# Transposing the attention and retention value tiles with vector block transposes and SBUF-to-SBUF DMA instead of TensorE

A Trainium2 kernel in Tile, reviewed for correctness before it was run.

## The reference

~~~python
import math
import jax, jax.numpy as jnp
from jax import lax
import numpy as np
D_MODEL = 1024
BATCH = 1
SEQ = 512
DEPTH = 2
N_META = 16
MIX_WIDTH = D_MODEL
FOX_WIDTH = MIX_WIDTH // 2
RET_WIDTH = MIX_WIDTH - FOX_WIDTH
FOX_HEAD_DIM = 64
FOX_HEADS = FOX_WIDTH // FOX_HEAD_DIM
RET_HEADS = 4
RET_HEAD_DIM = RET_WIDTH // RET_HEADS
D_FF = -(-8 * D_MODEL // (3 * 256)) * 256
BLOCK_Q = 128
RET_CHUNK = 128
ROPE_BASE = 10000.0
EPS = 1e-6
FGATE_BIAS_MEAN = 3.0
RET_LOG_GAMMA = tuple(math.log(1.0 - 2.0 ** (-5 - h)) for h in range(RET_HEADS))
IN_SIZES = (FOX_WIDTH, FOX_WIDTH, FOX_WIDTH, FOX_HEADS, RET_WIDTH, RET_WIDTH, RET_WIDTH, RET_WIDTH)
IN_COLS = sum(IN_SIZES)
SPLIT_POINTS = tuple(int(v) for v in np.cumsum(IN_SIZES)[:-1])
kernel_name = "hymba_fox_retnet_hybrid"
def rmsnorm(x, g):
    x32 = x.astype(jnp.float32)
    y = x32 * lax.rsqrt(jnp.mean(x32 * x32, axis=-1, keepdims=True) + EPS)
    return (y * g.astype(jnp.float32)).astype(x.dtype)
def rotate(x, cos, sin):
    half = x.shape[-1] // 2
    x1, x2 = x[..., :half], x[..., half:]
    c = cos[None, :, None, :].astype(x.dtype)
    s = sin[None, :, None, :].astype(x.dtype)
    return jnp.concatenate([x1 * c - x2 * s, x1 * s + x2 * c], axis=-1)
def fox_attention(q, k, v, logf):
    B, L, H, Dh = q.shape
    scale = Dh ** -0.5
    c = jnp.cumsum(logf, axis=1).transpose(0, 2, 1)
    qh = q.transpose(0, 2, 1, 3)
    kh = k.transpose(0, 2, 1, 3)
    vh = v.transpose(0, 2, 1, 3)
    pos = jnp.arange(L)
    def attend(q_blk, c_q, q_pos, k_, v_, c_k, k_pos):
        s = jnp.einsum('bhqd,bhkd->bhqk', q_blk, k_).astype(jnp.float32) * scale
        s = s + c_q[..., :, None] - c_k[..., None, :]
        s = jnp.where(k_pos[None, :] <= q_pos[:, None], s, -jnp.inf)
        p = jax.nn.softmax(s, axis=-1)
        return jnp.einsum('bhqk,bhkd->bhqd', p.astype(v_.dtype), v_)
    meta_out = attend(qh[:, :, :N_META], c[:, :, :N_META], pos[:N_META],
                      kh[:, :, :N_META], vh[:, :, :N_META], c[:, :, :N_META], pos[:N_META])
    n_blk = (L - N_META) // BLOCK_Q
    q_real = qh[:, :, N_META:].reshape(B, H, n_blk, BLOCK_Q, Dh).transpose(2, 0, 1, 3, 4)
    c_real = c[:, :, N_META:].reshape(B, H, n_blk, BLOCK_Q).transpose(2, 0, 1, 3)
    pos_real = pos[N_META:].reshape(n_blk, BLOCK_Q)
    real_out = lax.map(lambda a: attend(a[0], a[1], a[2], kh, vh, c, pos),
                       (q_real, c_real, pos_real))
    real_out = real_out.transpose(1, 2, 0, 3, 4).reshape(B, H, L - N_META, Dh)
    out = jnp.concatenate([meta_out, real_out], axis=2)
    return out.transpose(0, 2, 1, 3)
def retention_chunkwise(q, k, v):
    B, L, H, Dh = q.shape
    log_g = jnp.array(RET_LOG_GAMMA, dtype=jnp.float32)
    def intra(qc, kc, vc, n):
        idx = jnp.arange(n)
        diff = idx[:, None] - idx[None, :]
        dec = jnp.where(diff >= 0,
                        jnp.exp(jnp.maximum(diff, 0)[None].astype(jnp.float32) * log_g[:, None, None]),
                        0.0)
        s = jnp.einsum('bnhd,bmhd->bhnm', qc, kc).astype(jnp.float32) * dec
        return jnp.einsum('bhnm,bmhd->bnhd', s, vc.astype(jnp.float32))
    qm, km, vm = q[:, :N_META], k[:, :N_META], v[:, :N_META]
    o_meta = intra(qm, km, vm, N_META)
    m_idx = jnp.arange(N_META, dtype=jnp.float32)
    k_dec_meta = jnp.exp((N_META - 1 - m_idx)[:, None] * log_g[None, :])
    state0 = jnp.einsum('bmhd,bmhe->bhde', km.astype(jnp.float32) * k_dec_meta[None, :, :, None],
                        vm.astype(jnp.float32))
    C = RET_CHUNK
    n_chunks = (L - N_META) // C
    j_idx = jnp.arange(C, dtype=jnp.float32)
    q_dec = jnp.exp((j_idx + 1.0)[:, None] * log_g[None, :])[None, :, :, None]
    k_dec = jnp.exp((C - 1.0 - j_idx)[:, None] * log_g[None, :])[None, :, :, None]
    chunk_dec = jnp.exp(C * log_g)[None, :, None, None]
    def to_chunks(t):
        return t[:, N_META:].reshape(B, n_chunks, C, H, Dh).transpose(1, 0, 2, 3, 4)
    def step(state, xs):
        qc, kc, vc = xs
        o = intra(qc, kc, vc, C) + jnp.einsum('bjhd,bhde->bjhe', qc.astype(jnp.float32) * q_dec, state)
        state = chunk_dec * state + jnp.einsum('bjhd,bjhe->bhde', kc.astype(jnp.float32) * k_dec,
                                               vc.astype(jnp.float32))
        return state, o
    _, o_real = lax.scan(step, state0, (to_chunks(q), to_chunks(k), to_chunks(v)))
    o_real = o_real.transpose(1, 0, 2, 3, 4).reshape(B, L - N_META, H, Dh)
    return jnp.concatenate([o_meta, o_real], axis=1)
def head_groupnorm(o, g):
    mu = jnp.mean(o, axis=-1, keepdims=True)
    var = jnp.mean(jnp.square(o - mu), axis=-1, keepdims=True)
    y = (o - mu) * lax.rsqrt(var + EPS)
    B, L, H, Dh = o.shape
    return y.reshape(B, L, H * Dh) * g.astype(jnp.float32)
def hybrid_layer(h, attn_norm_g, w_in, b_fgate, ret_gn_g, w_out,
                 ffn_norm_g, w_gate, w_up, w_down, cos, sin):
    B, L, _ = h.shape
    xn = rmsnorm(h, attn_norm_g)
    proj = jnp.einsum('bld,dc->blc', xn, w_in)
    fq, fk, fv, flog, rq, rk, rv, rg = jnp.split(proj, SPLIT_POINTS, axis=-1)
    logf = jax.nn.log_sigmoid(flog.astype(jnp.float32) + b_fgate.astype(jnp.float32))
    fshape = (B, L, FOX_HEADS, FOX_HEAD_DIM)
    fox_out = fox_attention(fq.reshape(fshape), fk.reshape(fshape), fv.reshape(fshape), logf)
    fox_out = fox_out.reshape(B, L, FOX_WIDTH)
    rshape = (B, L, RET_HEADS, RET_HEAD_DIM)
    rq_ = rotate(rq.reshape(rshape), cos, sin)
    rk_ = rotate(rk.reshape(rshape), cos, sin) * (RET_HEAD_DIM ** -0.5)
    ret = retention_chunkwise(rq_, rk_, rv.reshape(rshape))
    ret = head_groupnorm(ret, ret_gn_g).astype(h.dtype)
    ret_out = jax.nn.silu(rg) * ret
    mix = jnp.concatenate([fox_out, ret_out], axis=-1)
    h = h + jnp.einsum('blc,cd->bld', mix, w_out)
    hn = rmsnorm(h, ffn_norm_g)
    ff = jax.nn.silu(jnp.einsum('bld,df->blf', hn, w_gate)) * jnp.einsum('bld,df->blf', hn, w_up)
    return h + jnp.einsum('blf,fd->bld', ff, w_down)
def setup_inputs(seed: int = 0) -> dict:
    key = jax.random.key(seed)
    ks = jax.random.split(key, 12)
    f32 = jnp.float32
    x = jax.random.normal(ks[0], (BATCH, SEQ, D_MODEL), f32)
    meta_tokens = jax.random.normal(ks[1], (N_META, D_MODEL), f32)
    attn_norm = 1.0 + 0.02 * jax.random.normal(ks[2], (DEPTH, D_MODEL), f32)
    w_in = jax.random.normal(ks[3], (DEPTH, D_MODEL, IN_COLS), f32) * D_MODEL ** -0.5
    b_fgate = FGATE_BIAS_MEAN + 0.5 * jax.random.normal(ks[4], (DEPTH, FOX_HEADS), f32)
    ret_gn = 1.0 + 0.02 * jax.random.normal(ks[5], (DEPTH, RET_WIDTH), f32)
    w_out = jax.random.normal(ks[6], (DEPTH, MIX_WIDTH, D_MODEL), f32) * MIX_WIDTH ** -0.5
    ffn_norm = 1.0 + 0.02 * jax.random.normal(ks[7], (DEPTH, D_MODEL), f32)
    w_gate = jax.random.normal(ks[8], (DEPTH, D_MODEL, D_FF), f32) * D_MODEL ** -0.5
    w_up = jax.random.normal(ks[9], (DEPTH, D_MODEL, D_FF), f32) * D_MODEL ** -0.5
    w_down = jax.random.normal(ks[10], (DEPTH, D_FF, D_MODEL), f32) * D_FF ** -0.5
    final_norm = 1.0 + 0.02 * jax.random.normal(ks[11], (D_MODEL,), f32)
    return {"x": x, "meta_tokens": meta_tokens, "attn_norm": attn_norm, "w_in": w_in,
            "b_fgate": b_fgate, "ret_gn": ret_gn, "w_out": w_out, "ffn_norm": ffn_norm,
            "w_gate": w_gate, "w_up": w_up, "w_down": w_down, "final_norm": final_norm}
def reference(x, meta_tokens, attn_norm, w_in, b_fgate, ret_gn, w_out, ffn_norm,
              w_gate, w_up, w_down, final_norm):
    B = x.shape[0]
    meta = jnp.broadcast_to(meta_tokens[None].astype(x.dtype), (B, N_META, D_MODEL))
    h = jnp.concatenate([meta, x], axis=1)
    L = h.shape[1]
    inv_freq = ROPE_BASE ** (-jnp.arange(0, RET_HEAD_DIM, 2, dtype=jnp.float32) / RET_HEAD_DIM)
    ang = jnp.arange(L, dtype=jnp.float32)[:, None] * inv_freq[None, :]
    cos, sin = jnp.cos(ang), jnp.sin(ang)
    for i in range(DEPTH):
        h = hybrid_layer(h, attn_norm[i], w_in[i], b_fgate[i], ret_gn[i], w_out[i],
                         ffn_norm[i], w_gate[i], w_up[i], w_down[i], cos, sin)
    h = rmsnorm(h, final_norm)
    return h[:, N_META:]
_drawn_inputs = setup_inputs
def setup_inputs(seed=0):
    import zlib
    import numpy as np
    out = dict(_drawn_inputs(seed))
    spreads = {}
    factors = {'ret_gn': 4.224, 'ffn_norm': 2.727, 'final_norm': 2.824}
    for name, (base, spread) in spreads.items():
        noise = np.random.default_rng([zlib.crc32(name.encode()), seed]).standard_normal(out[name].shape)
        drawn = base * np.exp(spread * noise) if base else spread * noise
        out[name] = __import__('jax').numpy.asarray(drawn.astype(out[name].dtype))
    for name, factor in factors.items():
        out[name] = (out[name] * factor).astype(out[name].dtype)
    return out
~~~

## The kernel before

This version passed the check below.

Parts that the change does not touch are left out, as marked.

~~~python
import math
from contextlib import ExitStack
import numpy as np
import concourse.bass as bass
import concourse.tile as tile
from concourse import mybir
from concourse._compat import with_exitstack
F32 = mybir.dt.float32
F32R = mybir.dt.float32r
AF = mybir.ActivationFunctionType
ALU = mybir.AluOpType
D = 1024
NK = D // 128
SEQ = 512
META = 16
T = SEQ + META
DEPTH = 2
FH = 8
FP = FH // 2
RH = 4
DFF = 2816
NF = DFF // 128
ROUNDS = ((0, 2), (2, 6), (6, 10), (10, 14), (14, 18), (18, 22))
PLAIN = 2
SEVENTHS = (1, 2, 3, 4)
SEVEN = (0, 1, 2, 3)
HB = NK // 2
EPS = 1e-6
NBLK = SEQ // 128
TP = 128 * (NBLK + 1)
GAMMA = tuple(1.0 - 2.0 ** (-5 - h) for h in range(RH))
NEG = -1.0e30
HALF = T // 2
PSTEP = 416
UP = 1
LEAD = 14
@with_exitstack
def hybrid_kernel(ctx, tc, x_t, w_in, w_fl, w_out, w_gate, w_up, w_down, vecs, b_fg, rope, decay, mask, ident, out_t):
    nc = tc.nc
    const = ctx.enter_context(tc.tile_pool(name="const", bufs=1))
    state = ctx.enter_context(tc.tile_pool(name="state", bufs=1))
    wp = ctx.enter_context(tc.tile_pool(name="wp", bufs=2))
    tmp = ctx.enter_context(tc.tile_pool(name="tmp", bufs=2))
    h = [state.tile([128, T], F32, name=f"h{k}") for k in range(NK)]
    idt = const.tile([128, 128], F32, name="idt")
    msk = const.tile([128, T], F32, name="msk")
    pick = const.tile([32 + FH, FH], F32, name="pick")
    vec = const.tile([128, vecs.shape[1]], F32, name="vec")
    nc.scalar.dma_start(vec, vecs)
    bfg = const.tile([FH, DEPTH], F32, name="bfg")
    ones = const.tile([128, 128], F32R, name="ones")
    nc.vector.memset(ones.bitcast(F32), 1.0)
    wide = tmp.tile([128, T], F32R, name="wide", tag="sg", bufs=1)[:, 0:512]
    nc.vector.memset(wide.bitcast(F32), 1.0)
    epsc = const.tile([128, 1], F32, name="epsc")
    nc.vector.memset(epsc, EPS)
    onec = const.tile([128, 1], F32, name="onec")
# ... lines 58 to 62 left out
    def enter(name, side="left"):
# ... lines 64 to 67 left out
        if name:
            cm = tc.tile_pool(name=name, bufs=1, side=side, reuse_waits="tile")
            phase[side] = name, cm
            phase[name] = cm.__enter__()
    def enter_att(l):
        enter("att")
        enter("fox", "right")
        q_tiles[:] = [phase["fox"].tile([128, T], F32R, name=f"qo{s}") for s in range(2)]
        k_tiles[:] = [phase["fox"].tile([128, T], F32R, name=f"kc{s}") for s in range(2)]
        f_tiles[:] = [phase["fox"].tile([32 + FH, T], F32R, name="fs")]
# ... lines 78 to 82 left out
        p_tiles[:] = [phase["fox"].tile([128, PSTEP * NBLK + 128], F32, name="pr")]
        zero(l, ends(p_tiles[0])[96:128, :, META:2 * META])
        v_tiles[:] = [phase["fox"].tile([128, TP], F32, name=f"pd{i}") for i in range(2)]
        for t in v_tiles:
            zero(l, t[:, T:TP])
        t_tiles[:] = [phase["fox"].tile([128, NBLK + 1, T], F32R, name=f"pt{i}") for i in "hl"]
# ... lines 89 to 92 left out
        pm_tiles[:] = [phase["att"].tile([32, 32], F32, name=f"pm{i}") for i in range(2)] if l == 0 else []
        for t in pm_tiles:
            zero(l, t)
        sum_tiles[:] = [phase["att"].tile([128, NBLK, 32], F32, name="ssum")]
        zero(l, sum_tiles[0])
        end_tiles[:] = [phase["att"].tile([128, META], F32R, name=f"re{i}") for i in range(2)]
# ... lines 99 to 102 left out
    def corners(t):
        return t.rearrange("p j c -> p (j c)").rearrange("p (n c) -> p n c", c=META)[:, ::(T + 128) // META]
    def repeat(vt, c0, n, at):
        nc.scalar.copy(vt[:, at:at + 32 * n].rearrange("p (n c) -> p n c", c=32)[:, :, 0:META],
                       vt[:, c0:c0 + META].unsqueeze(1).broadcast_to([128, n, META]))
# ... lines 108 to 125 left out
    def vcol(c):
        return vec[:, c:c + 1]
    def split(hi, lo, src, pinned=False):
        return [pin(f, pinned).ins for f in (nc.scalar.copy(hi, src), nc.vector.tensor_sub(lo, src, hi.bitcast(F32)))]
    jobs = []
    later = set()
    def fetch(j):
# ... lines 133 to 135 left out
        elif "raw" not in job:
            n = job["src"].shape[1]
            job["raw"] = wp.tile([128, NK, 128], F32, name="raw", tag="raw", bufs=4)
# ... lines 139 to 141 left out
    def slot(i):
        pool, n, size = (phase["ring"], f"f{i - 2}", HB) if i > 1 else (wp, f"{i}", NK)
        return [pool.tile([128, size, 128], F32R, name=p + n, tag=p + n, bufs=1) for p in ("whi", "wlo")]
# ... lines 145 to 179 left out
    def dense_steps(src, parts, pool=False, banks=False, ahead=(1, 4), own=None, wait=None, far=False, after=None):
        j = len(jobs)
        jobs.append({"src": src, "pool": pool, "own": own, "after": after})
        def chunk(k0, k, n, xs, cols, ps, done):
            def go():
# ... lines 185 to 197 left out
                if k == n - 1:
                    done(ps[0]) if wait is None else wait.append((ps[0], done))
                for half, at_step in enumerate(ahead):
                    if k0 + k == at_step:
# ... lines 202 to 228 left out
    def banks(ffn):
# ... lines 230 to 233 left out
        phase["banks"] = cms = [tc.tile_pool(name=n, bufs=k, space=bass.MemoryType.PSUM, reuse_waits="tile") for n, k in (("psd", 2), ("psa", 4))]
# ... lines 235 to 237 left out
    def bank_tile(key, n, i, shape):
# ... lines 239 to 244 left out
        return phase[key].tile([128, *shape], F32, name=tag, tag=tag, bufs=bufs)
# ... lines 246 to 252 left out
    def tt(name, dt=F32):
        tag, bufs = tags[name]
        return tmp.tile([128, T], dt, name=name, tag=tag, bufs=bufs)
    def at(tag, dt=F32R, shape=(128, T), bufs=None):
        return phase["att"].tile(list(shape), dt, name=tag, tag=tag, bufs=bufs)
    def fft(tag, dt=F32R, shape=(128, T), bufs=None):
        return phase["ffn"].tile(list(shape), dt, name=tag, tag=tag, bufs=bufs)
# ... lines 260 to 294 left out
    RSC = -1.0 / (2.0 * D)
    FULL = ((0, HALF), (HALF, T))
    REAL = ((META, T),)
# ... lines 298 to 301 left out
    def scale_split(st, gcol, cols, then=None):
        c = slice(cols[0][0], cols[-1][1])
        st["x"] = []
        for k in range(NK):
            xh = state.tile([128, T], F32R, name=f"xh{k}", tag=f"xh{k}")
            xl = state.tile([128, T], F32R, name=f"xl{k}", tag=f"xl{k}")
# ... lines 308 to 312 left out
            st["x"].append((xh, xl))
            st["ready"] = st["scaled"].ins
            if then and k in then:
                then[k]()
    def squares(st, cols, pinned=False, att=True):
        c = slice(cols[0][0], cols[-1][1])
        acc = tt("ss")
        for k in range(NK):
            if k == 0:
                first = nc.scalar.activation(acc[:, c], h[0][:, c], AF.Square)
                if pinned:
                    tc.keep_in_program_order(first)
            else:
                sq = tt("sq")
                more = nc.scalar.activation(sq[:, c], h[k][:, c], AF.Square)
                if pinned:
                    tc.keep_in_program_order(more)
                with ExitStack() if att else tc.high_priority():
                    nc.vector.tensor_add(acc[:, c], acc[:, c], sq[:, c])
        if pinned:
            st["acc"] = acc
            return
        with ExitStack() if att else tc.high_priority():
            st["parts"] = col_parts(acc, cols)
    def rstd(st, cols, rname="R", pinned=False):
# ... lines 338 to 340 left out
    V_ATTN, V_FFN, V_FIN, V_GN = 0, 2 * NK, 4 * NK, 5 * NK
    ROWS = ((0, 64), (64, 128))
    def load_gates(l, st):
        st["wfr"] = wp.tile([128, NK, FH], F32, name="wfr", tag="wfr", bufs=1)
        nc.sync.dma_start(st["wfr"], w_fl[l])
    def gate_weights(l, st, pinned=False):
        st["wf"] = [at(f"mx{p}2", shape=(128, HB, 128)) for p in "hl"]
        for i, wf in enumerate(st["wf"]):
            nc.gpsimd.memset(wf.bitcast(F32), 0.0)
            split(wf[:, :, 0:FH], wf[:, :, 32:32 + FH], st["wfr"][:, HB * i:HB * i + HB], pinned)
    def forget_gates(l, st):
        if l:
            load_gates(l, st)
            gate_weights(l, st)
        else:
            for t, src in ((bfg, b_fg), (idt, ident), (msk[:, T - 128:T], mask)):
                nc.sync.dma_start(t, src)
            nc.vector.tensor_add(pick, idt[0:32 + FH, 0:FH], idt[0:32 + FH, 32:32 + FH])
        wf = st["wf"]
# ... lines 360 to 367 left out
        for ps, (c0, c1) in zip(psf, FULL):
            with ExitStack() if l else tc.high_priority():
                with ExitStack() if l else tc.issue_after(st["rounding"]):
                    nc.scalar.copy(z2[:, c0:c1], ps[32:32 + FH, 0:c1 - c0])
                nc.vector.tensor_add(z[:, c0:c1], ps[0:FH, 0:c1 - c0], z2[:, c0:c1])
        st["z"] = z
    def forget_sums(l, st):
        z = st["z"]
        z2 = tt("z2")[0:FH]
        with ExitStack() if l else tc.high_priority():
            nc.vector.scalar_tensor_tensor(z, z, RSC, st["R"][0:FH, :], ALU.mult, ALU.mult)
            nc.scalar.activation(z2, z, AF.Abs, bias=bfg[:, l:l + 1])
            nc.scalar.activation(z2, z2, AF.Exp, scale=-1.0)
            nc.scalar.activation(z2, z2, AF.Ln, bias=onec[0:FH])
            nc.vector.tensor_scalar(z, z, bfg[:, l:l + 1], 0.0, ALU.add, ALU.min)
            nc.vector.tensor_tensor_scan(z2, z2, z, 0.0, ALU.add, ALU.subtract)
            nc.scalar.copy(f_tiles[0][0:FH], z2)
            nc.vector.tensor_sub(f_tiles[0][32:32 + FH], z2, f_tiles[0][0:FH].bitcast(F32))
    LOGS = "natural_log_exp_and_others"
    ROOTS = "abs_reciprocal_sqrt_and_small"
    def silu(t, then=None):
        nc.scalar.activation(t, t, AF.Silu)
        if then:
            tc.keep_in_program_order(nc.scalar.preload_act_table_set(then))
    def transpose_into(src, offs):
        out = []
        for j0 in range(0, len(offs), 4):
            grp = offs[j0:j0 + 4]
            ps = psum_a()
            for j, o in enumerate(grp):
                nc.tensor.transpose(ps[:, 128 * j:128 * j + 128], src[:, o:o + 128], idt)
            out.append((j0, len(grp), ps[:, 0:128 * len(grp)].rearrange("p (j q) -> p j q", j=len(grp))))
        return out
    def fox_dense(l, g, ly, real, st):
        QC = REAL if real else FULL
        first = l + g == 0
        def q_done(ps):
            tq = ps if first else tt("tq")
            with tc.high_priority() if first else ExitStack():
                nc.vector.scalar_tensor_tensor(sv(tq, real), sv(ps, real) if first else pv(ps, real), RSC / 8.0, sv(ly["R"], real), ALU.mult, ALU.mult)
            st["q"] = []
            for s in range(2):
                t = at(f"qs{s}")
                a0, a1 = ROWS[s]
                b0, b1 = ROWS[1 - s]
                for o in (q_tiles[s], t):
                    nc.scalar.copy(sv(o, real, a0, a1), sv(tq, real, a0, a1))
                nc.vector.tensor_sub(sv(t, real, b0, b1), sv(tq, real, a0, a1), sv(q_tiles[s], real, a0, a1).bitcast(F32))
                st["q"].append((q_tiles[s], t))
        def k_done(ps):
            tk = ps if first else tt("tq")
            nc.vector.scalar_tensor_tensor(sv(tk, False), sv(ps, False) if first else pv(ps, False), RSC, sv(ly["R"], False), ALU.mult, ALU.mult)
            st["k"] = []
            for s in range(2):
                kc = k_tiles[s]
                kx = at(f"kx{s}")
                a0, a1 = ROWS[s]
                b0, b1 = ROWS[1 - s]
                nc.scalar.copy(kc[a0:a1, :], tk[a0:a1, :])
                nc.scalar.copy(kx[b0:b1, :], tk[a0:a1, :])
                nc.vector.tensor_sub(kx[a0:a1, :], tk[a0:a1, :], kc[a0:a1, :].bitcast(F32))
                hd = 2 * g + s
                own, of = kc[b0:b0 + 32 + FH, :], f_tiles[0].bitcast(F32)
                if g:
                    nc.gpsimd.tensor_scalar(own, of, pick[:, hd:hd + 1], 0.0, ALU.mult, ALU.add)
                elif s:
                    nc.scalar.activation(own, of, AF.Copy, scale=pick[:, hd:hd + 1])
                else:
                    with tc.high_priority():
                        nc.vector.tensor_scalar(own, of, pick[:, hd:hd + 1], 0.0, ALU.mult, ALU.add)
                st["k"].append((kc, kx))
        def v_done(ps):
            vt = v_tiles[0]
            for t, (c0, c1) in zip(ps, FULL):
                nc.vector.scalar_tensor_tensor(vt[:, c0:c1], t[:, 0:c1 - c0], RSC, ly["R"][:, c0:c1],
                                               ALU.mult, ALU.mult)
            repeat(vt, SEQ, 1, SEQ + 32)
            if not real:
                repeat(vt, 0, 2, SEQ + 64)
            st["vt"] = vt
        def own():
            return [(HB, *[at(f"mx{p}{i}", shape=(128, HB, 128)) for p in "hl"]) for i in range(2)]
        return [dense_steps(w_in[l, 3 * g + i], [(0, lambda k: ly["x"][k], NK, c, f)], g > 0 or (i == 2 and not first), i == 2,
                            ((), (6, 6))[i] if first and i < 2 else (1, 4), own if first and i == 2 else None, ly["wait"] if first and i < 2 else None)
                for i, (c, f) in enumerate(((QC, q_done), (FULL, k_done), (FULL, v_done)))]
    def fox_steps(g, st, ly, real):
        blocks = list(range(0 if real else -1, NBLK))
        todo = [(s, b) for s in range(2) for b in blocks]
        by_dma = g < 3
        info = {}
        def values():
            st["v"] = [at(f"vv{s}", shape=(128, 5, 128)) for s in range(2)]
            for j0, n, p3 in transpose_into(st["vt"], KOFF):
                for s in range(2):
                    v = st["v"][s][:, j0:j0 + n]
                    a0, a1 = ROWS[s]
                    b0, b1 = ROWS[1 - s]
                    nc.scalar.copy(v[:, :, a0:a1], p3[:, :, a0:a1])
                    nc.vector.tensor_sub(v[:, :, b0:b1], p3[:, :, a0:a1], v[:, :, a0:a1].bitcast(F32))
            st["mt"] = at("mixt", F32)
        def span(b):
            nq = META if b < 0 else 128
            nk = META if b < 0 else META + 128 * (b + 1)
            return nq, nk, (0 if b < 0 else META + 128 * b)
        def scores(s, b):
            nq, nk, q0 = span(b)
            m0 = T - max(nk, 128)
            segs = FULL if nk == T else ((0, nk),)
            pt = take(pm_tiles, "pm") if b < 0 else p_tiles[0][:, PSTEP * b:PSTEP * b + nk]
            mins = []
            normalise()
            for c0, c1 in segs:
                sc = psum_a()
                for i, (qq, kk) in enumerate(zip(st["q"][s], st["k"][s])):
                    nc.tensor.matmul(sc[0:nq, 0:c1 - c0], qq[:, q0:q0 + nq], kk[:, c0:c1],
                                     start=(i == 0), stop=(i == 1))
                nm = tmp.tile([128, 1], F32, name="nmax", tag="nmax", bufs=6)
                with tc.high_priority():
                    nc.vector.tensor_tensor_reduce(pt[0:nq, c0:c1], sc[0:nq, 0:c1 - c0], msk[0:nq, m0 + c0:m0 + c1],
                                                   -1.0, 3.0e38, ALU.add, ALU.min, nm[0:nq])
                mins.append(nm)
            nmax = mins[0]
            if len(mins) > 1:
                nc.vector.tensor_tensor(nmax, mins[0], mins[1], ALU.min)
            if b < 0:
                rsum = tmp.tile([META, 1], F32, name="rsum", tag="rsum", bufs=4)
            else:
                if (s, b) == (0, 0):
                    st["sums"] = tmp.tile([128, NBLK, 2], F32, name="sums", tag="sums")
                rsum = st["sums"][:, b, s:s + 1]
            pr = pt[0:nq, 0:nk]
            nc.scalar.activation(pr, pr, AF.Exp, bias=nmax[0:nq], scale=-1.0, accum_out=rsum)
            info[s, b] = pt
            if b == blocks[-1]:
                st["ends"] = at("pe", F32, (32, NBLK, 32), 2)
                nc.vector.transpose(st["ends"], ends(p_tiles[0])[96:128])
            if b < 0:
                info["open"] = (pr, rsum)
            elif (s, b) == todo[-1]:
                if by_dma:
                    nc.vector.reciprocal(sum_tiles[0].rearrange("p b (r s) -> p b r s", s=8)[:, :, :, 0:2],
                                         st["sums"].unsqueeze(2).broadcast_to([128, NBLK, 4, 2]))
                    st["rows"] = tt("tq")[0:32, 0:SEQ]
                    turn_sums(0, 64)
                    return
                nc.vector.reciprocal(st["sums"], st["sums"])
                st["rows"] = tt("tq")
                nc.scalar.copy(st["rows"][:, 0:SEQ].rearrange("p (b s d) -> p b s d", b=NBLK, s=2),
                               st["sums"].unsqueeze(3).broadcast_to([128, NBLK, 2, 64]))
        def turn_sums(q0, q1):
            rows = st["rows"].rearrange("s (b t) -> s b t", b=NBLK)
            for q in range(q0, q1, 32):
                nc.vector.transpose(rows[:, :, q:q + 32], sum_tiles[0][q:q + 32])
        def spread_sums():
            st["all"] = at("sall", F32, (128, SEQ))
            for i in range(2):
                nc.sync.dma_start(st["all"][64 * i:64 * i + 64], st["rows"][i:32:8].unsqueeze(1).broadcast_to([4, 16, SEQ]))
        def normalise():
            if "open" in info:
                pr, rs = info.pop("open")
                nc.vector.reciprocal(rs, rs)
                nc.vector.tensor_scalar_mul(pr, pr, rs)
        def turn(s, b):
            nq, nk, q0 = span(b)
            pth, ptl = t_tiles
            if (s, b) == todo[-2]:
                normalise()
            if (s, b) == todo[-3] and by_dma:
                turn_sums(64, 128)
                spread_sums()
            if b < 0:
                e = at("pm", F32, (128, 32))[64:96]
                nc.vector.transpose(e, info[s, b])
                nc.scalar.copy(pth[64:64 + META, 4, 0:META], e[0:META, 0:META])
                nc.vector.tensor_sub(pth[96:96 + META, 4, 0:META], e[0:META, 0:META], pth[64:64 + META, 4, 0:META].bitcast(F32))
                return
            for j0, n, p3 in transpose_into(info[s, b], [128 * j for j in range(b + 1)]):
                split(pth[:, j0:j0 + n, q0:q0 + nq], ptl[:, j0:j0 + n, q0:q0 + nq], p3[:, :, 0:nq])
            if b == blocks[-1]:
                e = st["ends"][0:META, :, 32 - META:32]
                nc.scalar.copy(corners(pth)[0:META, 1:], e)
                nc.vector.tensor_sub(corners(ptl)[0:META, 1:4], e[:, 0:3], corners(pth)[0:META, 1:4].bitcast(F32))
                nc.vector.tensor_sub(pth[32:32 + META, 4, SEQ:T], e[:, 3], pth[0:META, 4, SEQ:T].bitcast(F32))
        def product(s):
            mt, v, pt = st["mt"], st["v"][s], t_tiles
            a0, a1 = ROWS[s]
            b0, b1 = ROWS[1 - s]
            ol = tt("ol")
            if not real:
                po = psum_a()
                nc.tensor.matmul(po[:, 0:META], v[:, 4, :], pt[0][:, 4, 0:META], start=True, stop=True)
                with tc.high_priority():
                    nc.scalar.copy(ol[a0:a1, 0:META], po[b0:b1, 0:META])
                    nc.vector.tensor_add(mt[a0:a1, 0:META], po[a0:a1, 0:META], ol[a0:a1, 0:META])
            po = psum_a()
            for i, j in [(i, j) for i in range(2) for j in range(4)] + [(0, 4)]:
                c0 = max(0, KOFF[j] - META)
                nc.tensor.matmul(po[:, c0:SEQ], v[:, j, :], pt[i][:, j, META + c0:T],
                                 start=(j == 0 and i == 0), stop=(j == 4))
            with tc.high_priority():
                nc.scalar.copy(ol[a0:a1, META:T], po[b0:b1, :])
                nc.vector.tensor_add(mt[a0:a1, META:T], po[a0:a1, :], ol[a0:a1, META:T])
            if s == 1:
                if by_dma:
                    rb = st["all"]
                else:
                    rb = psum_a()
                    for b in range(NBLK):
                        nc.tensor.transpose(rb[:, 128 * b:128 * b + 128], st["rows"][:, 128 * b:128 * b + 128], idt)
                nc.vector.tensor_mul(mt[:, META:T], rb, mt[:, META:T])
                mh, ml = mix_tile(2 * (g % 2))
                split(sv(mh, real), sv(ml, real), sv(mt, real))
                st["mix"] = (mh, ml)
        steps = []
        n = len(todo)
        lag = 3
        for i in range(n + lag):
            if i < n:
                steps.append(lambda a=todo[i]: scores(*a))
            if i == 1:
                steps.append(values)
            if i >= lag:
                s, b = todo[i - lag]
                if s == 1 and b == blocks[0]:
                    steps.append(late(lambda: product(0)))
                steps.append(lambda a=(s, b): turn(*a))
        steps.append(lambda: product(1))
        cut = len(steps) - lag - 1
        return steps[:cut], steps[cut:]
    KOFF = (0, 128, 256, 384, SEQ)
    KLEN = (128, 128, 128, 128, META)
    def ret_dense(l, hd, ly, real, st, which, other):
        QC = REAL if real else FULL
        def rope_done(nm, rl):
            def go(ps):
                xsw = tt("xsw")
                nc.scalar.copy(sv(xsw, rl, 0, 64), pv(ps, rl, 64, 128))
                nc.scalar.copy(sv(xsw, rl, 64, 128), pv(ps, rl, 0, 64))
                nc.vector.tensor_mul(sv(xsw, rl), sv(xsw, rl), sv(ly["sr"], rl))
                t1 = tt("tq")
                nc.vector.tensor_mul(sv(t1, rl), pv(ps, rl), sv(ly["cr"], rl))
                nc.vector.tensor_add(sv(t1, rl), sv(t1, rl), sv(xsw, rl))
                th = at(nm + "h")
                tl = at(nm + "l")
                split(sv(th, rl), sv(tl, rl), sv(t1, rl))
                st[nm] = (th, tl)
            return go
        def v_done(ps):
            vr = v_tiles[1]
            nc.vector.scalar_tensor_tensor(sv(vr, False), pv(ps, False), RSC, sv(ly["R"], False), ALU.mult, ALU.mult)
            repeat(vr, SEQ, 2, SEQ + 32)
            st["vr"] = vr
        def g_done(ps):
            sg = tt("sg")
            nc.vector.scalar_tensor_tensor(sv(sg, real), pv(ps, real), RSC, sv(ly["R"], real), ALU.mult, ALU.mult)
            st["sg"] = sg
            if hd > 1:
                with tc.issue_after(other["rounded"]) if hd == 2 else ExitStack():
                    silu(sv(sg, real), LOGS)
                return
            u, v = sv(tt("ge"), real), sv(at("gr", F32), real)
            x = sv(sg, real)
            nc.vector.tensor_scalar_max(u, x, -80.0)
            nc.scalar.activation(u, u, AF.Exp, scale=-1.0)
            nc.scalar.activation(v, u, AF.Ln, bias=onec)
            nc.scalar.activation(v, v, AF.Exp, scale=-1.0)
            st["open"] = u, v, x
        base = 3 * FP + 4 * hd
        job = {"q": (0, QC, rope_done("rq", real)), "k": (1, FULL, rope_done("rk", False)),
               "v": (2, FULL, v_done), "g": (3, QC, g_done)}
        return sum([dense_steps(w_in[l, base + job[c][0]], [(0, lambda k: ly["x"][k], NK, job[c][1], job[c][2])], True)
                    for c in which], [])
    def ret_steps(l, hd, st, real):
        QC = REAL if real else FULL
        qlo = META if real else 0
        kept = {}
        def values():
            vh = at("rvh", shape=(128, 5, 128))
            vl = at("rvl", shape=(128, 5, 128))
            mean = tmp.tile([128, 5, 1], F32, name="mean", tag="mean")
            for j0, n, p3 in transpose_into(st["vr"], KOFF):
                c = tt("sq")[:, 0:128 * n].rearrange("p (j d) -> p j d", j=n)
                mn = mean[:, j0:j0 + n]
                with tc.high_priority():
                    nc.vector.tensor_reduce(mn, p3, axis=mybir.AxisListType.X, op=ALU.add)
                    nc.vector.scalar_tensor_tensor(c, mn.broadcast_to([128, n, 128]), -1.0 / 128.0, p3, ALU.mult, ALU.add)
                if j0 < 4:
                    split(vh[:, j0:j0 + n], vl[:, j0:j0 + n], c)
                else:
                    nc.scalar.copy(vh[0:64, 4], c[0:64, 0])
                    nc.scalar.copy(vl[64:128, 4], c[64:128, 0])
                    nc.vector.tensor_sub(vh[64:128, 4], c[64:128, 0], vl[64:128, 4].bitcast(F32))
            st["rv"] = (vh, vl)
        def q_start(j):
            return max(qlo, KOFF[j] if j < 4 else SEQ)
        def scores(grp):
            if grp[0] == 0:
                dec = at("dec", F32, (128, T), 1)
                nc.sync.dma_start(dec, decay[hd])
                st["dec"] = dec
            dec = st["dec"]
# ... lines 669 to 673 left out
            for j in grp:
                q0 = q_start(j)
                d0 = q0 - KOFF[j]
                n = T - q0
                kn = KLEN[j]
                for c0, c1 in (((0, HALF), (HALF, n)) if n > 512 else ((0, n),)):
                    if ps is None or n > 512:
                        ps = psum_a()
                    off = used if len(grp) > 1 else 0
                    sc = ps[0:kn, off:off + c1 - c0]
                    ko = KOFF[j]
                    for i, (a, b) in enumerate(((kh, qh), (kh, ql), (kl, qh))):
                        nc.tensor.matmul(sc, a[:, ko:ko + kn], b[:, q0 + c0:q0 + c1], start=(i == 0), stop=(i == 2))
# ... lines 687 to 693 left out
            full = used if kn == 128 else used - n
            with tc.high_priority() if hd == RH - 1 and grp[0] == 2 else ExitStack():
                st["rounded"] = nc.scalar.copy(sh[:, 0:full], sd[:, 0:full]).ins
                nc.vector.tensor_sub(sl[:, 0:full], sd[:, 0:full], sh[:, 0:full].bitcast(F32))
            if full < used:
                e = end_tiles[hd % 2]
                d4 = sd[0:kn, full:used]
                nc.scalar.copy(e[0:kn], d4)
# ... lines 702 to 705 left out
        def product(grp):
# ... lines 707 to 711 left out
            for j in grp:
# ... lines 713 to 716 left out
                if j == 4:
                    nc.tensor.matmul(po[:, SEQ - META:SEQ], vh[:, 4, :], kept["e"], start=False, stop=True)
                else:
                    for i, (a, b) in enumerate(((vh, sh), (vh, sl), (vl, sh))):
                        nc.tensor.matmul(po[:, qa - META:SEQ], a[:, j, :], b[:, used + qa - q0:used + T - q0],
                                         start=(j == 0 and i == 0), stop=False)
                if j == 0 and not real:
                    pm = psum_a()
                    for i, (a, b) in enumerate(((vh, sh), (vh, sl), (vl, sh))):
                        nc.tensor.matmul(pm[:, 0:META], a[:, 0, :], b[:, 0:META], start=(i == 0), stop=(i == 2))
                    nc.scalar.copy(d[:, 0:META], pm[:, 0:META])
                if j == 4:
                    nc.scalar.copy(d[:, META:T], po)
                    sq = tt("sq")
                    if hd == RH - 1:
                        sh, sl = tt("sqh", F32R), tt("sql", F32R)
                        with tc.high_priority():
# ... lines 734 to 749 left out
        def head_norm():
            d = st["d"]
            r = col_rstd(st["parts"], 128, QC, "r", aside=hd == 2 and not real, mark=st)
            gn = tmp.tile([128, 1], F32, name="gn", tag="gn")
# ... lines 754 to 760 left out
        G = ((0,), (1,), (2, 3, 4))
# ... lines 762 to 782 left out
    def ffn(l, st, real, last):
        QC = REAL if real else FULL
        t0 = META if real else 0
        w = (T - t0) // 2
        HC = ((t0, t0 + w), (t0 + w, T))
# ... lines 788 to 933 left out
        class Pair:
# ... lines 935 to 939 left out
            def load(self):
                if "r" not in self.t:
                    t = self.t["r"] = wp.tile([128, NK, 128], F32, name="raw", tag="raw", bufs=4)
# ... lines 943 to 1002 left out
        class Unit:
# ... lines 1004 to 1013 left out
            def load(self):
                if "a" not in self.t:
                    for n, src, pool, tag, bufs in (("a", w_gate, wp, "raw", 4), ("b", w_up, phase["ffn"], "fraw", 2)):
                        self.t[n] = pool.tile([128, NK, 128], F32, name=tag, tag=tag, bufs=bufs)
# ... lines 1018 to 1108 left out
        def down_jobs(p, f0, f1):
            n = f1 - f0
            t = {}
            def load():
                if t:
                    return
                t["r"] = wp.tile([128, NK, 128], F32, name="raw", tag="raw", bufs=4)
# ... lines 1116 to 1232 left out
        else:
            PA, PB = (t0, t0 + 272), (t0 + 272, T)
# ... lines 1235 to 1371 left out
    gf = const.tile([128, NK], F32, name="gf")
    nc.vector.tensor_scalar_mul(gf, vec[:, V_FIN:V_FIN + NK], RSC)
    def layer(l):
        real = l == DEPTH - 1
        QC = REAL if real else FULL
# ... lines 1377 to 1379 left out
        def ropes():
            for i, n in enumerate(("cr", "sr")):
                t = at(n, F32)
                nc.sync.dma_start(t, rope[i])
                nc.vector.scalar_tensor_tensor(t, t, RSC, ly["R"], ALU.mult, ALU.mult)
                ly[n] = t
        def fd(g):
            return fox_dense(l, g, ly, real, fox[g])
        def rd(hd, which):
            return ret_dense(l, hd, ly, real, ret[hd], which, ret[RH - 1])
        mixes = [[fox[0], ret[0], fox[1], ret[1]], [fox[2], ret[2], fox[3], ret[3]]]
        fs = [fox_steps(g, fox[g], ly, real) for g in range(FP)]
        rs = [ret_steps(l, hd, ret[hd], real) for hd in range(RH)]
        plan = []
        def start():
            if l == 0:
# ... lines 1396 to 1404 left out
                for k in range(NK):
                    nc.sync.dma_start(h[k], x_t[k])
                    if k in (1, 3):
                        piece(nc.sync, *((2, 4) if k == 1 else (4, NK)))
                load_gates(0, ly)
                upto = {0: 2, 1: 4, 3: NK}
# ... lines 1411 to 1417 left out
        def start_ring():
            enter("ring", "right")
            convert(ff["first"][0])
        def more_ring(i):
            return lambda: convert(ff["first"][i])
        def start_ffn():
            scale_split(ff, V_FFN + l * NK, QC)
# ... lines 1425 to 1431 left out
        def aside():
            for i, (ps, done) in enumerate(ly["wait"]):
                t = tt("tq")
                pin(nc.scalar.copy(sv(t, False), pv(ps, False)))
                ly["wait"][i] = t, done
            convert(4, NK, True)
        def scaled():
            t, done = ly["wait"].pop(0)
            done(t)
        sums = [lambda: forget_sums(l, ly)]
        plan = [lambda: banks(False), lambda: enter_att(l), start]
        if l == 0:
            plan += [lambda: squares(ly, FULL, True, False)] + qk[:-2] + [first_parts] + gates + qk[-2:] + stats + [aside] + sums + [scaled] * 2
        else:
            plan += [lambda: squares(ly, FULL)] + q[:7] + stats + q[7:] + gates + sums + k
        plan += v + [ropes]
        def ret_places(hd, *places):
            f = rs[hd]
            return list(zip(places, (f[0], f[1], f[2], f[4], f[3], f[5], f[6], f[7], f[8], f[9])))
        for g in range(2):
            main, rest = fs[g]
            m0, r0, places = (((7 if l else 12, 31 if l else 33), (34, 40.5), (13 if l else 17.5, 33.5, 35.5, 38.3 if l else 38.6, 39, 40.5, 43, 44, 47.5, 48)),
                              ((0.5, 31.5), (32, 40), (13, 33.5, 35.5, 39.5, 39, 41.5, 43, 44, 47.5, 48)))[g]
            plan += merge(rd(g, "vqkg") + sum(fd(g + 1), []),
                          spread(main, *m0), spread(rest, *r0), ret_places(g, *places))
        main, rest = fs[2]
        op = out_proj(l, 0, mixes[0], real)
        op[:8] = op[0:3] + op[4:7] + [op[3], op[7]]
        plan += merge(op + sum(fd(3), []), spread(main, 4, 30.5), spread(rest, 32, 42))
        main, rest = fs[3]
        base = rd(2, "qkv") + rd(3, "qkv") + rd(2, "g") + rd(3, "g")
        late_marks = ret[3]
        marks = [late_marks, (late_marks, "squared", None), (late_marks, "power", None), (late_marks, "gated", "mixed")]
        op = out_proj(l, 1, mixes[1], real, marks)
# ... lines 1466 to 1474 left out
    plan = [f for l in range(DEPTH) for f in layer(l)]
    with tc.manual_schedule(engines={mybir.EngineType.PE}):
        run(plan)
    enter(None, "right")
    enter(None)
    banks(None)
def _tables():
# ... lines 1482 to 1487 left out
    q = np.arange(T)[None, :]
    for hd in range(RH):
        decay[hd] = np.where(q >= k, np.exp(np.maximum(q - k, 0) * math.log(GAMMA[hd])), 0.0)
    decay = (decay * 128.0 ** -0.5).astype(np.float32)
    mask = np.where(np.arange(128)[None, :] <= np.arange(128)[:, None], 0.0, NEG).astype(np.float32)
    return rope, decay, mask, np.eye(128, dtype=np.float32)
def kernel(x, meta_tokens, attn_norm, w_in, b_fgate, ret_gn, w_out, ffn_norm, w_gate, w_up, w_down, final_norm):
# ... lines 1495 to 1502 left out
    for p in range(FP):
        for o in (0, 512, 1024):
            cols.append(np.arange(o + 128 * p, o + 128 * p + 128))
    for hd in range(RH):
        for o in (1544, 2056, 2568, 3080):
            cols.append(np.arange(o + 128 * hd, o + 128 * hd + 128))
    cols = np.concatenate(cols)
    def tiles(w):
# ... lines 1511 to 1516 left out
    wo = a["w_out"].reshape(DEPTH, 8, 128, D)[:, order].reshape(DEPTH, 2, 4, 128, 4, 2, 128).transpose(0, 1, 4, 3, 5, 2, 6).reshape(DEPTH, 2, 4, 128, 8, 128)
    ins = {
        "x_t": x_t,
        "w_in": tiles(wi[:, :, cols]),
# ... lines 1521 to 1534 left out
    for n, v in ins.items():
        v = np.ascontiguousarray(v)
        arrays[n] = v
        args.append(nc.dram_tensor(n, v.shape, mybir.dt.from_np(v.dtype), kind="ExternalInput").ap())
    args.append(nc.dram_tensor("out_t", (NK, 128, SEQ), F32, kind="ExternalOutput").ap())
# ... lines 1540 to 1545 left out
~~~

## The change

The value projections come out feature-major and must become key-major before the probability products. For most FoX pairs and the first two retention heads, the change takes the four full 128-key blocks off TensorE and PSUM. One VectorE 32x32 block transpose writes a scratch tile, and four DMAs put its blocks back into the value tile in key-major order. The hi/lo rounding and the retention centring then read that tile through strided views, and the steps are placed later so that the DMAs have time to land.

~~~diff
--- before.py
+++ after.py
@@ -388,8 +388,14 @@
     def silu(t, then=None):
         nc.scalar.activation(t, t, AF.Silu)
         if then:
             tc.keep_in_program_order(nc.scalar.preload_act_table_set(then))
+    def turn_by_dma(vt):
+        z = tt("tq")[:, 0:SEQ]
+        nc.vector.transpose(z.rearrange("p (c j t) -> p c j t", c=4, j=4), vt[:, 0:SEQ].rearrange("p (j t c) -> p c j t", c=4, j=4))
+        for a in range(4):
+            nc.sync.dma_start(vt[:, 128 * a:128 * a + 128],
+                              z[32 * a:32 * a + 32].rearrange("t (c e) -> t c e", c=4))
     def transpose_into(src, offs):
         out = []
         for j0 in range(0, len(offs), 4):
             grp = offs[j0:j0 + 4]
@@ -443,8 +449,10 @@
                                                ALU.mult, ALU.mult)
             repeat(vt, SEQ, 1, SEQ + 32)
             if not real:
                 repeat(vt, 0, 2, SEQ + 64)
+            if 0 < l + g and g < 3:
+                turn_by_dma(vt)
             st["vt"] = vt
         def own():
             return [(HB, *[at(f"mx{p}{i}", shape=(128, HB, 128)) for p in "hl"]) for i in range(2)]
         return [dense_steps(w_in[l, 3 * g + i], [(0, lambda k: ly["x"][k], NK, c, f)], g > 0 or (i == 2 and not first), i == 2,
@@ -453,19 +461,27 @@
     def fox_steps(g, st, ly, real):
         blocks = list(range(0 if real else -1, NBLK))
         todo = [(s, b) for s in range(2) for b in blocks]
         by_dma = g < 3
+        first = g == 3 or g == 0 and not real
         info = {}
         def values():
             st["v"] = [at(f"vv{s}", shape=(128, 5, 128)) for s in range(2)]
-            for j0, n, p3 in transpose_into(st["vt"], KOFF):
+            for j0, n, p3 in transpose_into(st["vt"], KOFF) if first else [(4, 1, transpose_into(st["vt"], KOFF[4:])[0][2])]:
                 for s in range(2):
                     v = st["v"][s][:, j0:j0 + n]
                     a0, a1 = ROWS[s]
                     b0, b1 = ROWS[1 - s]
                     nc.scalar.copy(v[:, :, a0:a1], p3[:, :, a0:a1])
                     nc.vector.tensor_sub(v[:, :, b0:b1], p3[:, :, a0:a1], v[:, :, a0:a1].bitcast(F32))
             st["mt"] = at("mixt", F32)
+        def more_values():
+            for s in range(2):
+                a0, a1 = ROWS[s]
+                b0, b1 = ROWS[1 - s]
+                hi, lo = (st["v"][s][:, 0:4, c0:c1].rearrange("p j (a d) -> p j a d", a=2) for c0, c1 in ((a0, a1), (b0, b1)))
+                with tc.issue_after(info["exp"]):
+                    split(hi, lo, st["vt"][:, 256 * s:256 * s + 256].rearrange("p (a j d) -> p j a d", a=2, j=4))
         def span(b):
             nq = META if b < 0 else 128
             nk = META if b < 0 else META + 128 * (b + 1)
             return nq, nk, (0 if b < 0 else META + 128 * b)
@@ -495,9 +511,9 @@
                 if (s, b) == (0, 0):
                     st["sums"] = tmp.tile([128, NBLK, 2], F32, name="sums", tag="sums")
                 rsum = st["sums"][:, b, s:s + 1]
             pr = pt[0:nq, 0:nk]
-            nc.scalar.activation(pr, pr, AF.Exp, bias=nmax[0:nq], scale=-1.0, accum_out=rsum)
+            info["exp"] = nc.scalar.activation(pr, pr, AF.Exp, bias=nmax[0:nq], scale=-1.0, accum_out=rsum).ins
             info[s, b] = pt
             if b == blocks[-1]:
                 st["ends"] = at("pe", F32, (32, NBLK, 32), 2)
                 nc.vector.transpose(st["ends"], ends(p_tiles[0])[96:128])
@@ -585,8 +601,10 @@
             if i < n:
                 steps.append(lambda a=todo[i]: scores(*a))
             if i == 1:
                 steps.append(values)
+            if i == lag + 2 and not first:
+                steps.append(more_values)
             if i >= lag:
                 s, b = todo[i - lag]
                 if s == 1 and b == blocks[0]:
                     steps.append(late(lambda: product(0)))
@@ -615,8 +633,10 @@
         def v_done(ps):
             vr = v_tiles[1]
             nc.vector.scalar_tensor_tensor(sv(vr, False), pv(ps, False), RSC, sv(ly["R"], False), ALU.mult, ALU.mult)
             repeat(vr, SEQ, 2, SEQ + 32)
+            if hd < 2:
+                turn_by_dma(vr)
             st["vr"] = vr
         def g_done(ps):
             sg = tt("sg")
             nc.vector.scalar_tensor_tensor(sv(sg, real), pv(ps, real), RSC, sv(ly["R"], real), ALU.mult, ALU.mult)
@@ -644,14 +664,23 @@
         def values():
             vh = at("rvh", shape=(128, 5, 128))
             vl = at("rvl", shape=(128, 5, 128))
             mean = tmp.tile([128, 5, 1], F32, name="mean", tag="mean")
-            for j0, n, p3 in transpose_into(st["vr"], KOFF):
+            turned = transpose_into(st["vr"], KOFF if hd > 1 else KOFF[4:])
+            if hd < 2:
+                turned = [(0, 4, None), (4, 1, turned[0][2])]
+            for j0, n, p3 in turned:
                 c = tt("sq")[:, 0:128 * n].rearrange("p (j d) -> p j d", j=n)
                 mn = mean[:, j0:j0 + n]
-                with tc.high_priority():
-                    nc.vector.tensor_reduce(mn, p3, axis=mybir.AxisListType.X, op=ALU.add)
-                    nc.vector.scalar_tensor_tensor(c, mn.broadcast_to([128, n, 128]), -1.0 / 128.0, p3, ALU.mult, ALU.add)
+                with tc.high_priority() if p3 is not None else ExitStack():
+                    if p3 is None:
+                        p3 = st["vr"][:, 0:SEQ].rearrange("p (a j d) -> p j a d", a=4, j=4)
+                        nc.vector.tensor_reduce(mn, p3, axis=mybir.AxisListType.XY, op=ALU.add)
+                        nc.vector.tensor_scalar_mul(mn, mn, 1.0 / 128.0)
+                        nc.vector.tensor_sub(c.rearrange("p j (a d) -> p j a d", a=4), p3, mn.unsqueeze(3).broadcast_to([128, 4, 4, 32]))
+                    else:
+                        nc.vector.tensor_reduce(mn, p3, axis=mybir.AxisListType.X, op=ALU.add)
+                        nc.vector.scalar_tensor_tensor(c, mn.broadcast_to([128, n, 128]), -1.0 / 128.0, p3, ALU.mult, ALU.add)
                 if j0 < 4:
                     split(vh[:, j0:j0 + n], vl[:, j0:j0 + n], c)
                 else:
                     nc.scalar.copy(vh[0:64, 4], c[0:64, 0])
@@ -1446,8 +1475,9 @@
             plan += [lambda: squares(ly, FULL)] + q[:7] + stats + q[7:] + gates + sums + k
         plan += v + [ropes]
         def ret_places(hd, *places):
             f = rs[hd]
+            places = (places[0] + (7 if hd < 2 else 0), *places[1:])
             return list(zip(places, (f[0], f[1], f[2], f[4], f[3], f[5], f[6], f[7], f[8], f[9])))
         for g in range(2):
             main, rest = fs[g]
             m0, r0, places = (((7 if l else 12, 31 if l else 33), (34, 40.5), (13 if l else 17.5, 33.5, 35.5, 38.3 if l else 38.6, 39, 40.5, 43, 44, 47.5, 48)),
~~~

## The check

The check is the build for the chip, then a run in the instruction-level simulator with its race detector on. The run must end, and the outputs must be finite and agree with the reference within bounds. The ways it can end:

A. it passes
B. a data race: two accesses to the same memory (SBUF, PSUM or DRAM) that nothing orders, a PSUM bank conflict among them
C. a semaphore race: a wait that different increments can meet, or an increment or clear that is not ordered with a wait and can change what the wait sees
D. deadlock or hang: instructions wait on each other for ever, whether the build finds the cycle, the simulator stops, or the run times out
E. NaN or inf turns up in an output or on the way
F. wrong values: finite, but they differ from the reference by more than the check allows
G. a read of memory that was never written or still holds another tile's data, or an access out of bounds
H. the build refuses the kernel: no space, an operand or instruction that the hardware rules do not allow, or a check of the builder such as low-precision accumulation
I. the chip stops the program with an error

## The review, before the run

**Layout of `turn_by_dma`.** The input view `"p (j t c) -> p c j t"` reads key 128j+4t+c. After the 32x32 block transposes, `z[32a+t, 128c+32j+e]` holds `vt[32a+e, 128j+4t+c]`. The DMA source `z[32a:32a+32]` viewed as `t (c e)` runs in the order t, c, 128 contiguous values. The destination `vt[:, 128a:128a+128]` runs over partition 4t+c. The result is `vt[p, 128a+32j+e]` = feature 32a+e of key 128j+p. Source and destination both hold 16384 elements. Their shapes differ, but `spread_sums` already sends `[4, 16, SEQ]` into 64 partitions in the passing version.

**Readers.**
- `more_values` views columns 256s to 256s+256 as `(a j d)`, a=2. Those are features 64s+32a+d, which is `ROWS[s]`. `hi` and `lo` each split their own 64 columns as `(a d)`, so the order agrees.
- The retention path views `(a j d)`, a=4, and reduces XY over a and d, giving one sum per key. It scales by 1/128 and subtracts, which matches the old `-1/128 * sum + p3`.
- The fifth block still goes through `transpose_into(..., KOFF[4:])`. It reads columns 512 to 640, which the DMAs never touch.

**Who turns and who reads turned.** FoX turns when `0 < l + g and g < 3`. The reader skips the turned path when `g == 3 or g == 0 and not real`. With two layers these are exact complements. Retention uses `hd < 2` on both sides.

**Ordering on `vt`.** The `repeat` copies are traced before the turn, so their reads of columns 0:16 and 512:528 see the feature-major data. The block transpose reads all 512 columns before any DMA overwrites them, a WAR that Tile tracks. The four DMAs write disjoint columns.

`more_values` is traced after `scores(todo[5])`. `product(0)` comes at i=7 (real) or 8, so all of `v[:, 0:4]` is written before the matmuls read it. The next FoX group's `v_done` is the last dense job of the merge, while `main` ends near place 31 to 33. `vt` is therefore not overwritten early. Retention `values` moves to 20 or 24.5, after its own v job and before the first scores at 33.5.

**Slots.** `z` adds a use of the slots behind `tt("tq")`. The old code already needs at least two slots there: `aside` holds two at once. `z` lives only from one VectorE instruction to four DMAs, with no TensorE step inside its life. `rows` is held roughly within places 27 to 34 for g<3, and no dense job with a `tq` finishes in that window. The two waiting tiles of layer 0 are consumed before the first `z`. There is no cycle, and no new SBUF.

**`issue_after(info["exp"])`.** The edge points from an already traced exp to later ACT copies. Of TensorE's work that exp needs only earlier steps, so TensorE's manual order cannot close a loop.

**Uninitialised reads.** `z[:, 0:512]` is written whole before it is read. `vt[:, T:TP]` is still zeroed and repeated as before.

**PSUM.** There are fewer `psum_a` tiles, and no accumulation group changes.

**Operand rules.** The new views have at most three free dimensions, and the old `reciprocal` already used that many. The Trainium skill's page on DVE scalar operands and state gives the two-tensor layout three 3-D patterns, so `tensor_sub` fits. Its VectorE page says the transpose yields independent 32x32 blocks, which is what the index algebra assumes. Everything is F32, and the F32R tiles are still written by the rounding copy and the subtract.

**Least trust.** `tensor_reduce(mn, p3, axis=XY)` takes a rank-4 input and a rank-3 output `[128, 4, 1]`. The visible precedent is X with rank 3 into rank 3, so a strict builder could object to the shape. The four-dimensional operand of `nc.vector.transpose` on 128 partitions is the next doubt, because earlier uses had 32 partitions and at most two free dimensions. Neither contradicts a rule in view.

Chances: A 0.80, B 0.02, C 0.01, D 0.04, E 0.01, F 0.04, G 0.02, H 0.05, I 0.01.

Forecast: A

## The result

The version passed the check. It also gave the right result on a Trainium2 chip.

## Why

The version passed the build, the simulator with its race detector, and a run on a Trainium2 chip. No run with a part left out is shown, so the reasons below come from reading the code.

**The permutation closes.** The transpose reads `vt[:, 0:SEQ].rearrange("p (j t c) -> p c j t", c=4, j=4)`, so t has 32 values and the key is 128j+4t+c. Each 32x32 block leaves old `vt[32a+e, 128j+4t+c]` in `z[32a+t, 128c+32j+e]`. The DMA source `z[32 * a:32 * a + 32].rearrange("t (c e) -> t c e", c=4)` runs t, then c, then 128 values, and the destination `vt[:, 128 * a:128 * a + 128]` takes them at partition 4t+c. Partition p therefore holds, at column 128a+32j+e, feature 32a+e of key 128j+p. Both readers use `(a j d)` and decode exactly that.

Writing `(j c t)` in the input view would have broken it. Key 128j+32c+t would then land on partition 4t+c, and the values would be finite but permuted.

**The DMA steps partitions only in the leading dimension.** The source's c and e lie inside one row of `z`, and the destination's partition is its first dimension. The Trainium skill's page on DMA says that an SBUF-side pattern which steps partitions in a later dimension builds, runs and mis-addresses. Putting c or j on partitions in a later dimension would have met that rule.

**The overwrite of `vt` is ordered.** Each DMA reads `z`, which the transpose writes, so a DMA that waits for `z` also waits for the transpose's reads of `vt`. `repeat(vt, 0, 2, SEQ + 64)` also reads columns 0:16, on ScalarE. It is traced before `turn_by_dma(vt)`, so Tile sees a write after a read. If the two calls were exchanged, the repeat would copy turned data into the fifth block, with no race.

The four DMAs write disjoint columns, and columns from 512 on are left alone for `transpose_into(st["vt"], KOFF[4:])`.

**Writer and reader agree on which groups are turned.** `0 < l + g and g < 3` selects groups 1 and 2 in layer 0 and groups 0, 1 and 2 in layer 1. `first = g == 3 or g == 0 and not real` is its complement. Without the `0 < l + g` term, layer 0's first group would be turned by DMA and again by TensorE.

**The split comes early enough.** With `lag` 3, `more_values` is traced at i=5. `product(0)` is traced at i=7 in the last layer and i=8 in the first. The tile `v_tiles[0]` is shared by all FoX groups of a layer, and the next group's `v_done` belongs to the last dense job of the merge, which by the place numbers comes after `main`. Had `more_values` moved behind it, Tile would have faithfully ordered a read of the wrong group's values.

**The mean is unchanged.** The XY reduction runs over a and d, which is all 128 features of one key. The factor 1/128 is a power of two, so scaling `mn` separately loses nothing in the normal range.

**What the evidence does not settle.** The slot count of `tq`, the code of `spread`, `merge` and `late`, and the number of steps in a dense job are left out. That `z` fits its slots without deadlock rests on the passing run. Whether the change is faster is not shown.

## On a chip

A simulator pass leaves open whether the chip addresses the reshaping SBUF-to-SBUF DMAs the same way and keeps every read behind the landed data; the DMA skill page says only the full completion semaphore guarantees landing. Here the chip run gave the right result too. No count of chip runs is given, so rarer timings rest on the code's dependencies.

## The review in hindsight

The forecast was right. The deciding step was the index algebra: "The result is `vt[p, 128a+32j+e]` = feature 32a+e of key 128j+p", followed by matching both readers to it and showing that the two gating conditions are exact complements.

The doubts under "Least trust" did not come true: the build took both the XY reduction and the 128-partition transpose.

Two steps could have been fuller. The precedent of `spread_sums` rightly answered whether differing shapes are accepted, but the review did not state the addressing argument: neither side of the new DMA steps partitions outside its first dimension. The sentence "no dense job with a `tq` finishes in that window" gives no count, and it depends on lines that are left out. It is consistent with the pass but was not proved by the visible code.

## What to carry to other kernels

When a transpose is rebuilt from 32x32 block transposes and DMAs, write the full index equation from the old element to the new one, and check every reader's view against it. Check that each SBUF side of the DMA steps partitions only in its first dimension. When a buffer changes layout in place, list every reader traced before and after the change, and evaluate the writer's and the readers' conditions over all trips; dependency tracking orders accesses but does not know which layout a reader expects.
